# A change to a kernel

A Trainium2 kernel in Tile. Each change is traced through the code before it is run; then its result is given, and at the end why.

## The reference

~~~python
import numpy as np
def setup_inputs():
    batch, dim = 1024, 4096
    return {
        "x": np.random.randn(batch, dim).astype(np.float32),
        "y": np.random.randn(batch, dim).astype(np.float32),
    }
def reference(x: np.ndarray, y: np.ndarray) -> np.ndarray:
    z = x * y
    return (0.5 * z * (1 + np.tanh(np.sqrt(2 / np.pi) * (z + 0.044715 * z ** 3)))).astype(np.float32)
import numpy as _np_drawn
_drawn = setup_inputs
def setup_inputs():
    _np_drawn.random.seed(50398192)
    return _drawn()
~~~

## The kernel

This version passes the check below.

~~~python
from contextlib import ExitStack
import concourse.bass as bass
import concourse.tile as tile
from concourse import bass_utils, mybir
from concourse._compat import with_exitstack
F32 = mybir.dt.float32
GELU = mybir.ActivationFunctionType.Gelu_apprx_tanh
PIECES = [(0, 1280), (1280, 17664), (17664, 32768)]
Y_LOADS = [(1280, 17664, 4056), (17664, 32768, 0), (0, 1280, 15104)]
Y_FREE = [0, 3, 4]
STEPS = [[4096] * 4, [2048] * 7 + [768], [1280]]
STORES = [(1280, 17664), (17664, 32768), (0, 1280)]
Y_BUF = 20440
def _hoist(nc, issued):
    here = nc.cur_bb.bb.instructions
    first = nc.main_func.blocks[0].instructions
    for ins in issued:
        del here[next(k for k, i in enumerate(here) if i is ins or i.name == ins.name)]
    engine = issued[0].engine
    at = next(
        k
        for k, i in enumerate(first)
        if i.engine == engine and type(i).__name__ == "InstDrain"
    )
    first[at:at] = issued
@with_exitstack
def kernel_body(
    ctx: ExitStack,
    tc: tile.TileContext,
    x: bass.AP,
    y: bass.AP,
    out: bass.AP,
):
    nc = tc.nc
    P = nc.NUM_PARTITIONS
    def columns(t, a, b):
        flat = t.flatten_outer_dims().rearrange("r c -> (r c)")
        pa, pb = next(q for q in PIECES if q[0] <= a and b <= q[1])
        return flat[P * pa : P * pb].rearrange("(p c) -> p c", p=P)[:, a - pa : b - pa]
    tc.close()
    tc.compile()
    xs = nc.alloc_sbuf_tensor("xs", [P, PIECES[-1][1]], F32).ap()
    ys = nc.alloc_sbuf_tensor("ys", [P, Y_BUF], F32).ap()
    sem_x = [nc.alloc_semaphore(f"sem_x{i}") for i in range(len(PIECES))]
    sem_y = [nc.alloc_semaphore(f"sem_y{i}") for i in range(len(Y_LOADS))]
    sem_mul = nc.alloc_semaphore("sem_mul")
    sem_act = nc.alloc_semaphore("sem_act")
    sem_o = [nc.alloc_semaphore(f"sem_o{i}") for i in range(len(STORES))]
    def load_x(i, engine=nc.sync):
        a, b = PIECES[i]
        return engine.dma_start(out=xs[:, a:b], in_=columns(x, a, b)).then_inc(sem_x[i], 16)
    def load_y(i):
        a, b, r = Y_LOADS[i]
        return nc.sync.dma_start(
            out=ys[:, r : r + b - a], in_=columns(y, a, b)
        ).then_inc(sem_y[i], 16)
    _hoist(nc, [load_x(0).ins])
    _hoist(nc, [load_x(1, nc.scalar).ins])
    nc.sync.wait_ge(sem_x[0], 16)
    load_y(0)
    load_x(2)
    for i in range(1, len(Y_LOADS)):
        if Y_FREE[i]:
            nc.sync.wait_ge(sem_mul, Y_FREE[i])
        load_y(i)
    nc.scalar.wait_ge(sem_x[0], 16)
    n = 0
    done = {}
    for i, (a, b, r) in enumerate(Y_LOADS):
        for j, (xa, xb) in enumerate(PIECES):
            if xa <= a < xb:
                nc.vector.wait_ge(sem_x[j], 16)
        nc.vector.wait_ge(sem_y[i], 16)
        c = a
        for w in STEPS[i]:
            nc.vector.tensor_mul(
                out=xs[:, c : c + w],
                in0=xs[:, c : c + w],
                in1=ys[:, r + c - a : r + c - a + w],
            ).then_inc(sem_mul, 1)
            n += 1
            done[c + w] = n
            nc.scalar.wait_ge(sem_mul, n)
            nc.scalar.activation(
                out=xs[:, c : c + w], in_=xs[:, c : c + w], func=GELU
            ).then_inc(sem_act, 1)
            c += w
    for i, (a, b) in enumerate(STORES):
        if i == 0:
            nc.sync.wait_ge(sem_y[-2], 16)
        nc.sync.wait_ge(sem_act, done[b])
        nc.sync.dma_start(out=columns(out, a, b), in_=xs[:, a:b]).then_inc(sem_o[i], 16)
    for i in range(len(STORES) - 1):
        nc.sync.wait_ge(sem_o[i], 16)
    nums = sorted(s.num for s in [*sem_x, *sem_y, *sem_o[:-1], sem_mul, sem_act])
    assert nums == list(range(nums[0], nums[-1] + 1))
    nc.sync.sem_clear(range(nums[0], nums[-1] + 1))
    nc.sync.wait_ge(sem_o[-1], 16).then_inc(sem_o[-1], -16)
_INS = ['x', 'y']
_OUTS = [((1024, 4096), 'float32')]
def kernel(**inputs):
    import numpy as _np
    import concourse.bacc as _bacc
    import concourse.tile as _tile
    from concourse import mybir as _mybir
    from concourse.bass_utils import run_bass_kernel_spmd as _run
    nc = _bacc.Bacc("TRN2", target_bir_lowering=False, num_devices=1)
    arrays, args = {}, []
    for name in _INS:
        a = _np.ascontiguousarray(inputs[name])
        if a.dtype.kind in "iu":
            a = a.astype(_np.int64)
        arrays[f"in_{name}_dram"] = a
        args.append(nc.dram_tensor(f"in_{name}_dram", a.shape, _mybir.dt.from_np(a.dtype), kind="ExternalInput").ap())
    for i, (shape, dtype) in enumerate(_OUTS):
        dt = _mybir.dt.from_np(_np.dtype(dtype))
        args.append(nc.dram_tensor(f"out_{i}_dram", shape, dt, kind="ExternalOutput").ap())
    with _tile.TileContext(nc) as tc:
        kernel_body(tc, *args)
    r = _run(nc, [arrays], core_ids=[0])
    got = tuple(r.results[0][f"out_{i}_dram"] for i in range(len(_OUTS)))
    return got[0]
~~~

## The check

Each version is built for the chip and then run in the instruction-level simulator with its race detector on. The run must end, and the outputs must be finite and agree with the reference within bounds. A version can fail by a data race, a semaphore race, a deadlock, NaN or inf, wrong values, a read of memory that it has not written, or a refusal by the build. The simulator fills memory that was never written with NaN and refuses most reads of bytes that still belong to an earlier tile. Tile gives a tile its slot at its first write; tiles of one tag take their slots in the order in which the code first writes them, while other ready work may be reordered; a deadlock over slots is found when the kernel is built.

## Change 1, to the kernel above

~~~diff
--- before.py
+++ after.py
@@ -87,7 +87,7 @@
             c += w
     for i, (a, b) in enumerate(STORES):
         if i == 0:
-            nc.sync.wait_ge(sem_y[-2], 16)
+            nc.sync.wait_ge(sem_y[-2], 4)
         nc.sync.wait_ge(sem_act, done[b])
         nc.sync.dma_start(out=columns(out, a, b), in_=xs[:, a:b]).then_inc(sem_o[i], 16)
     for i in range(len(STORES) - 1):
~~~

### Trace

1. The diff has one hunk. In the store loop, for `i == 0`, the Sync wait on `sem_y[-2]` changes its threshold from 16 to 4. `Y_LOADS` has three entries, so this is `sem_y[1]`. No buffer, shape or index changes.

2. Who increments `sem_y[1]`? Only `load_y(1)`: `nc.sync.dma_start(out=ys[:, r : r + b - a], ...).then_inc(sem_y[i], 16)` with `(17664, 32768, 0)`. It writes `ys[:, 0:15104]`, 128 partitions by 60416 bytes. Its users are `nc.vector.wait_ge(sem_y[i], 16)` at i = 1, the changed Sync wait, and `nc.sync.sem_clear(...)` at the end.

3. Sync's queue in program order:
- hoisted `load_x(0)`; wait `sem_x[0] >= 16`; `load_y(0)`; `load_x(2)`;
- wait `sem_mul >= 3`; `load_y(1)`; wait `sem_mul >= 4`; `load_y(2)`;
- the changed wait; `sem_act >= done[17664]`; store 0;
- `sem_act >= done[32768]`; store 1; `sem_act >= done[1280]`; store 2;
- waits on `sem_o[0]` and `sem_o[1]`; the clear; the wait on `sem_o[2]`.

4. The values of `done`. `Y_LOADS[0]` takes 4 steps of 4096 from 1280 to 17664, so `done[17664] = 4`. `Y_LOADS[1]` takes 7 × 2048 + 768 = 15104 columns in 8 steps, n = 5 to 12, so `done[32768] = 12`. `Y_LOADS[2]` is one step of 1280, so `done[1280] = 13`.

5. Can the new wait hang? `load_y(1)` is issued before it on the same queue and needs only `sem_mul >= 3`, which Vector reaches from `load_x(1)` and `load_y(0)`. The count climbs to 16, past 4. The clear comes later on Sync itself. The wait is always met.

6. Does store 0 depend on the bytes of `load_y(1)`? It reads `xs[:, 1280:17664]` and writes `columns(out, 1280, 17664)`. That range of `xs` is written by `load_x(1)`, multiplies 1 to 4 and activations 1 to 4. The chain is `sem_x[1] >= 16` on Vector, `nc.scalar.wait_ge(sem_mul, n)` on Scalar, and `nc.sync.wait_ge(sem_act, done[b])` with value 4 on Sync. Store 0 touches no byte of `ys`, so `sem_act >= 4` alone guards its data.

7. Are the readers of `ys[:, 0:15104]` still guarded? Multiplies 5 to 12 read `ys[:, 0:2048]` first, `ys[:, 6144:8192]` at n = 8, and `ys[:, 14336:15104]` last. All follow `nc.vector.wait_ge(sem_y[1], 16)`, which the diff leaves at the full count. No memory access loses its ordering, and the output values stay the same.

8. Is the clear still ordered after all increments of `sem_y[1]`? Sync passes `sem_act >= 12` before store 1. Activation 12 follows multiply 12, which follows Vector's wait for `sem_y[1] >= 16`. The full 16 has therefore arrived and Vector's wait is past before `sem_clear`. That chain does not run through the changed line.

9. What meets a threshold of 4? The Trainium skill, "DMA: Bandwidth & Descriptors", states that a DMA runs on up to 16 engines that finish independently, each posting +1 after its own data. A 128-partition transfer uses all 16, and only the full 16 means that the data has landed. An intermediate value does not tell which bytes have arrived. So `sem_y[1]` goes from 0 to 16 through sixteen unordered increments. `wait_ge(sem_y[1], 4)` is met by whichever four engines finish first, a set that differs between schedules. The old threshold needed all sixteen and had one way to be met. The new one lies inside the span of a single DMA's increment and marks no defined event: it is a wait that different increments can meet.

10. Does an earlier line on Sync make the wait already satisfied at 16? Before it, Sync has waited on `sem_x[0] >= 16`, `sem_mul >= 3` and `sem_mul >= 4`. Multiply 4 belongs to `Y_LOADS[0]` and precedes Vector's wait on `sem_y[1]`. Nothing Sync has seen implies that `load_y(1)` is complete, so the ambiguity stands on every schedule.

11. Could the build refuse the line? The same page asks kernel authors to wait for multiples of 16 on a DMA semaphore, yet it reports hardware runs with waits at 15, 12 and 1, so such a wait can be encoded. The increment stays at 16. The printed lines show no check on the threshold.

12. Weighing. Steps 5 to 8 close the hang, the data race and the late increment at the clear. Step 9 leaves a partial wait on a DMA's completion count, present on every schedule, though no data depends on it. The forecast is a semaphore race at `nc.sync.wait_ge(sem_y[-2], 4)`. A pass is the second possibility, since `sem_act >= 4` protects store 0 without that wait.

Verdict before the run: it fails with a semaphore race (chance of passing: 24 in 100).

### Result

The version failed with a semaphore race.

~~~text
SemaphoreRace: SP (I-139) waits for semaphore $104 sem_y1 >= 4, which can be met part-way through SP (I-89) (incremented it to 16): on hardware the wait may pass before all of it has landed.
~~~

## Trying a fix

Step 9 found this: sem_y1 >= 4 on SP can be met part-way through I-89, the load that raises it to 16. By steps 6 and 8 neither store 0 nor the clear needs this wait. Dropping it lets store 0 start before the load completes, as the change intended.

~~~diff
--- before.py
+++ after.py
@@ -87,6 +87,4 @@
             c += w
     for i, (a, b) in enumerate(STORES):
-        if i == 0:
-            nc.sync.wait_ge(sem_y[-2], 4)
         nc.sync.wait_ge(sem_act, done[b])
         nc.sync.dma_start(out=columns(out, a, b), in_=xs[:, a:b]).then_inc(sem_o[i], 16)
~~~

The only partial wait on a DMA count is gone; Vector still waits for sem_y[1] at 16. Store 0 is guarded by sem_act >= 4. The risk is the clear of sem_y[1], which Sync no longer observes directly. It is ordered through sem_act >= 12 and Vector's wait, just as sem_x[1] and sem_y[2] are already covered through sem_act. A pass is very likely. Chance of passing: 95 in 100.

The patched version passed the check.

The run confirms that store 0 and the clear pass the check without the wait on `sem_y[1]`; the patched version was not run on a chip. The patch cures the fault by removing the partial wait. It gives up the pacing: no part of `load_y(1)` now has to land before store 0 is issued, where the change still asked for a count of 4. No other printed wait on a DMA semaphore has a partial threshold.

## Why change 1 failed

The rule is in the message and agrees with the Trainium skill, "DMA: Bandwidth & Descriptors": only the full 16 means that everything has landed. Before the change, the threshold of 16 needed all sixteen increments.

By the code, only the checker objects (not run on a chip). The wait can pass early on hardware, but `sem_act` guards store 0, and Vector's full wait guards the readers of `ys` and, through `sem_act`, the clear. The line likely only paces store 0.

The trace in hindsight. The forecast was right. Step 9 decided it, and step 10 supported it by showing that no earlier Sync wait implies completion of `load_y(1)`.

The failing run settles two doubts. The build accepts the partial threshold, which step 11 could only infer from hardware runs in the skill and from the printed lines. The checker flags the wait although no data depends on it, which removes the pass that step 12 left open. The patched version passes with no wait by Sync on `sem_y[1]`, in line with steps 6 and 8. No second fault showed.

To carry over. When a change lowers a wait on a DMA's semaphore, compare the threshold with the DMA's `then_inc` count and check whether an earlier wait on the same engine already implies the full count. A value inside one DMA's 16 marks no completion, and the checker reported it here even though other waits guarded the data. Where other waits guard everything, the partial wait can be dropped.
